# A change to a kernel

A Trainium2 kernel in Tile. Each change is traced through the code before it is run; then its result is given, and at the end why.

## The inputs

From the reference program:

~~~python
D_MODEL = 1024
BATCH = 1
SEQ = 1024
DEPTH = 1
D_MIX = D_MODEL
D_RWKV = D_MIX // 2
D_CONV = D_MIX - D_RWKV
HEAD_DIM = 64
N_RWKV_HEADS = D_RWKV // HEAD_DIM
N_CONV_GROUPS = D_CONV // HEAD_DIM
W_LORA = 32
A_LORA = 32
V_LORA = 32
G_LORA = 96
CONV_WIDTH = 31
FFN_CONV_WIDTH = 3
D_FF = 2816
GLU_COLS = 2 * D_CONV
RWKV_COLS = 3 * D_RWKV + W_LORA + A_LORA + G_LORA
COLS_FIRST = GLU_COLS + RWKV_COLS
COLS_REST = COLS_FIRST + V_LORA
RMS_EPS = 1e-6
LN_EPS = 1e-5
GN_EPS = 64e-5
kernel_name = "rwkv7_conformer_hymba_convffn_trunk"
_drawn_inputs = setup_inputs
def setup_inputs(seed: int = 0) -> dict:
    key = jax.random.key(seed)
    ks = iter(jax.random.split(key, 40))
    f32 = jnp.float32
    def nrm(shape, scale):
        return jax.random.normal(next(ks), shape, f32) * scale
    def unif(shape, lo, hi):
        return jax.random.uniform(next(ks), shape, f32, lo, hi)
    L, Lr = DEPTH, DEPTH - 1
    return {
        "x": nrm((BATCH, SEQ, D_MODEL), 1.0),
        "w_in_first": nrm((D_MODEL, COLS_FIRST), D_MODEL ** -0.5),
        "mu_first": unif((RWKV_COLS,), 0.0, 1.0),
        "w_in_rest": nrm((Lr, D_MODEL, COLS_REST), D_MODEL ** -0.5),
        "mu_rest": unif((Lr, RWKV_COLS + V_LORA), 0.0, 1.0),
        "vres_v0": nrm((Lr, D_RWKV), 0.5),
        "vres_up": nrm((Lr, V_LORA, D_RWKV), 0.1),
        "decay_w0": unif((L, D_RWKV), -6.0, 1.0),
        "decay_up": nrm((L, W_LORA, D_RWKV), 0.1),
        "iclr_a0": nrm((L, D_RWKV), 0.5),
        "iclr_up": nrm((L, A_LORA, D_RWKV), 0.1),
        "gate_up": nrm((L, G_LORA, D_RWKV), G_LORA ** -0.5),
        "k_k": 0.85 + nrm((L, D_RWKV), 0.05),
        "k_a": 1.0 + nrm((L, D_RWKV), 0.05),
        "r_k": nrm((L, N_RWKV_HEADS, HEAD_DIM), 0.1),
        "lnx_g": 1.0 + nrm((L, D_RWKV), 0.05),
        "lnx_b": nrm((L, D_RWKV), 0.01),
        "cconv_w": nrm((L, CONV_WIDTH, D_CONV), CONV_WIDTH ** -0.5),
        "cconv_b": nrm((L, D_CONV), 0.01),
        "cln_g": 1.0 + nrm((L, D_CONV), 0.05),
        "cln_b": nrm((L, D_CONV), 0.01),
        "w_out": nrm((L, D_MIX, D_MODEL), D_MIX ** -0.5),
        "norm_pre_mix": 1.0 + nrm((L, D_MODEL), 0.05),
        "norm_post_mix": 1.0 + nrm((L, D_MODEL), 0.05),
        "norm_pre_ffn": 1.0 + nrm((L, D_MODEL), 0.05),
        "norm_post_ffn": 1.0 + nrm((L, D_MODEL), 0.05),
        "ffn_up": nrm((L, D_MODEL, 2 * D_FF), D_MODEL ** -0.5),
        "ffn_conv_w": nrm((L, FFN_CONV_WIDTH, 2 * D_FF), FFN_CONV_WIDTH ** -0.5),
        "ffn_conv_b": nrm((L, 2 * D_FF), 0.01),
        "ffn_down": nrm((L, D_FF, D_MODEL), D_FF ** -0.5),
    }
def setup_inputs(seed=0):
    import zlib
    import numpy as np
    out = dict(_drawn_inputs(seed))
    spreads = {}
    factors = {'decay_up': 3.732, 'lnx_b': 8.0, 'cconv_b': 4.803, 'cln_b': 8.0, 'ffn_conv_b': 7.022}
    for name, (base, spread) in spreads.items():
        noise = np.random.default_rng([zlib.crc32(name.encode()), seed]).standard_normal(out[name].shape)
        drawn = base * np.exp(spread * noise) if base else spread * noise
        out[name] = __import__('jax').numpy.asarray(drawn.astype(out[name].dtype))
    for name, factor in factors.items():
        out[name] = (out[name] * factor).astype(out[name].dtype)
    return out
~~~

## The kernel

This version passes the check below.

~~~python
import math
from contextlib import ExitStack, contextmanager
from types import SimpleNamespace
import numpy as np
import concourse.bacc as bacc
import concourse.bass as bass
import concourse.mybir as mybir
import concourse.tile as tile
from concourse.bass_utils import run_bass_kernel_spmd
F32 = mybir.dt.float32
F32R = mybir.dt.float32r
BF16 = mybir.dt.bfloat16
AF = mybir.ActivationFunctionType
ALU = mybir.AluOpType
AX = mybir.AxisListType
PSUM = bass.MemoryType.PSUM
DRAM = bass.MemoryType.DRAM
P = 128
SEQ = 1024
D = 1024
KT = D // P
HALF = 512
QUARTER = 256
CH = 64
NCH = QUARTER // CH
NH = 8
D_RWKV = 512
D_CONV = 512
W_LORA = 32
A_LORA = 32
G_LORA = 96
CONV_W = 31
D_FF = 2816
FT = D_FF // P
GLU = 2 * D_CONV
RMS_EPS = 1e-6
LN_EPS = 1e-5
GN_EPS = 64e-5
DECAY = math.exp(-0.5)
POOL_LO = 4
WB = (2, 2, 2)
BUFS = {"rk": 4, "v": 2, "gd": 1, "pt": 6, "l8": 5, "cb": 6, "r": 3,
        "bvg": 2, "mixr": 1, "co": 6, "c": 4, "cacc": 1, "t2": 2, "ct": 1}
PRIO = {"rwkv": 1000, "norm": 200000, "conv": 300000, "proj": 400000}
PARAMS = [
    ("mu_r", 4), ("mu_k", 4), ("mu_v", 4), ("mu_wa", 1), ("mu_g", 1),
    ("k_k", 4), ("k_a", 4), ("r_k", 4), ("lnx_g", 4), ("lnx_b", 4),
    ("w0", 4), ("a0", 4), ("cb", 4), ("cln_g", 4), ("cln_b", 4),
    ("pre_mix", 8), ("pre_ffn", 8), ("cw", 4 * CONV_W),
    ("fw", 3 * 2 * FT), ("fb", 2 * FT),
]
POFF = {}
_o = 0
for _n, _c in PARAMS:
    POFF[_n] = _o
    _o += _c
NPAR = _o
CONSTS = [("ident", 128), ("blk", 128), ("mask", 65), ("scan", 256)]
COFF = {}
_o = 0
for _n, _c in CONSTS:
    COFF[_n] = (_o, _o + _c)
    _o += _c
NCONST = _o
def constants():
    c = np.zeros((P, NCONST), np.float32)
    def put(name, v):
        c[:, COFF[name][0]:COFF[name][1]] = v
    i = np.arange(P)
    put("ident", np.eye(P))
    put("blk", (i[:, None] // 64) == (i[None, :] // 64))
    put("mask", (i[:, None] % CH) <= np.arange(-1, CH)[None, :])
    put("scan", (np.arange(QUARTER) % CH != 0)[None, :])
    return c
class Trunk:
    def __init__(self, ctx, tc, a):
        self.ctx, self.tc, self.nc, self.a = ctx, tc, tc.nc, a
        self.at = dict(PRIO)
        self.n = self.nw = 0
        self.pool_lo = 0
    def nm(self, s):
        self.n += 1
        return f"{s}_{self.n}"
    @contextmanager
    def stream(self, name):
        old, self.tc.cur_priority = self.tc.cur_priority, self.at[name]
        yield
        self.at[name], self.tc.cur_priority = self.tc.cur_priority, old
    def bank(self, tag="pb"):
        return self.psum.tile([P, 512], F32, tag=tag, bufs=self.banks[tag], name=self.nm(tag))
    def tl(self, tag, shape, dt=F32):
        return self.mix.tile(shape, dt, tag=tag, bufs=BUFS[tag], name=self.nm(tag))
    def par(self, name, j, n=P):
        c = POFF[name] + j
        return self.params[:n, c:c + 1]
    def con(self, name):
        return self.const[:, COFF[name][0]:COFF[name][1]]
    def mm(self, out, lhsT, rhs, start=True, stop=True, skip=False):
        return self.nc.tensor.matmul(out, lhsT, rhs, start=start, stop=stop, skip_group_check=skip)
    def after(self, i, first):
        self.tc.add_manual_dep(
            i.ins, first.ins.name,
            mybir.DependencyInfo(mybir.DependencyClass.NoSync, mybir.DependencyReason.DATA),
            reason="the bank's first matmul clears it")
    def transpose(self, out, in_, n=P):
        self.nc.tensor.transpose(out, in_, self.con("ident")[:n, :n])
    def rstd(self, out, ssum, scale, eps, tag="var"):
        n = out.shape[1]
        v = self.small.tile([P, 8], F32, tag=tag, name=self.nm("var"))
        self.nc.vector.tensor_scalar(v[:, :n], ssum, scale, eps, ALU.mult, ALU.add)
        self.nc.gpsimd.tensor_tensor(out, v[:, :n], self.mhalf[:, :n], ALU.pow)
    def split(self, hi, lo, src, pool=False):
        self.nc.scalar.copy(hi, src)
        eng = self.nc.gpsimd if pool else self.nc.vector
        eng.tensor_tensor(lo, src, hi.bitcast(F32), ALU.subtract)
    def weight(self, src, shape):
        with self.tc.high_priority():
            raw = self.wp.tile(shape, F32, tag="wr", bufs=WB[0], name=self.nm("wr"))
            self.nc.sync.dma_start(raw, src)
            hi = self.wp.tile(shape, F32R, tag="wh", bufs=WB[1], name=self.nm("wh"))
            lo = self.wp.tile(shape, F32R, tag="wl", bufs=WB[2], name=self.nm("wl"))
            self.nw += 1
            self.split(hi, lo, raw, self.nw % 4 < self.pool_lo)
        return hi, lo
    def setup(self):
        nc, tc, ctx, a = self.nc, self.tc, self.ctx, self.a
        pool = lambda name, **kw: ctx.enter_context(tc.tile_pool(name=name, bufs=1, **kw))
        self.cp = pool("const")
        self.small = ctx.enter_context(tc.tile_pool(name="small", bufs=4))
        self.wp = ctx.enter_context(tc.tile_pool(name="wp", bufs=1))
        self.hp = ctx.enter_context(tc.tile_pool(name="hp", bufs=2 * KT))
        self.dp = pool("dram", space=DRAM)
        cp = self.cp
        self.params = cp.tile([P, NPAR], F32, name="params")
        nc.sync.dma_start(self.params, a["params"])
        self.const = cp.tile([P, NCONST], F32, name="const")
        nc.sync.dma_start(self.const, a["consts"])
        self.mhalf = cp.tile([P, 8], F32, name="mhalf")
        nc.gpsimd.memset(self.mhalf, -0.5)
        self.mixd = self.dp.tile([SEQ, D], F32, name="mixd")
        self.x1d = self.dp.tile([SEQ, D], F32, name="x1d")
        self.ssq = cp.tile([P, 8, 4], F32, name="ssq")
    def setup_mixer(self, ctx):
        nc, tc, a = self.nc, self.tc, self.a
        pool = lambda name, bufs=1: ctx.enter_context(tc.tile_pool(name=name, bufs=bufs))
        cp = pool("mconst")
        self.mix = pool("mix")
        self.psum = ctx.enter_context(tc.tile_pool(name="psum", bufs=1, space=PSUM))
        self.banks = {"pb": 2, "pn": 1, "pe": 2}
        self.xs = [self.psum.tile([P, 512], F32, name=f"xs{g}") for g in range(2)]
        self.dw = cp.tile([P, 1024], F32, name="dw")
        self.Y = self.psum.tile([P, 512], F32, name="Y")
        self.lora = cp.tile([P, 2, D_RWKV], F32, name="lora")
        nc.sync.dma_start(self.lora, a["lora"])
        n = POFF["k_k"]
        self.omu = cp.tile([P, n], F32, name="omu")
        nc.vector.tensor_scalar(self.omu, self.params[:, :n], -1.0, 1.0, ALU.mult, ALU.add)
        ka = POFF["k_a"]
        self.hw0 = cp.tile([P, 8], F32, name="hw0")
        nc.vector.tensor_scalar(self.hw0, self.params[:, POFF["w0"]:POFF["w0"] + 8], 0.5, None, ALU.mult)
        self.ka = cp.tile([P, 8], F32, name="ka")
        ka = self.params[:, POFF["k_a"]:POFF["k_a"] + 4]
        nc.vector.tensor_scalar(self.ka[:, 0:4], ka, 0.5, None, ALU.mult)
        nc.vector.tensor_scalar(self.ka[:, 4:8], ka, -0.5, 1.0, ALU.mult, ALU.add)
        cw = self.params[:, POFF["cw"]:POFF["cw"] + 4 * CONV_W]
        nc.vector.tensor_scalar(cw, cw, 0.5, None, ALU.mult)
        self.carry = cp.tile([P, n], F32, name="carry")
        self.ccarry = cp.tile([P, 4, CONV_W - 1], F32, name="ccarry")
    def channels(self, rows, gname, hs, toks):
        nc = self.nc
        n = len(rows) * P
        per = 512 // n
        for k0 in range(0, KT, per):
            ps = self.bank("pn")
            for i in range(per):
                k = k0 + i
                for t, row in enumerate(rows):
                    o = (k % 4) * P
                    self.transpose(ps[:, i * n + t * P:i * n + (t + 1) * P], row[k // 4][:, o:o + P])
            for i in range(per):
                g = self.par(gname, k0 + i)
                hi, lo = hs[k0 + i]
                pv = ps[:, i * n:(i + 1) * n]
                nc.scalar.activation(hi[:, toks], pv, AF.Copy, scale=g)
                nc.vector.scalar_tensor_tensor(lo[:, toks], pv, g, hi[:, toks].bitcast(F32), ALU.mult, ALU.subtract)
    def pairs(self, what):
        return [tuple(self.hp.tile([P, HALF], F32R, tag="h", name=self.nm(what)) for _ in range(2))
                for _ in range(KT)]
    def norm_rows(self, h, rows):
        nc = self.nc
        for t, row in enumerate(rows):
            rs = slice(h * HALF + t * P, h * HALF + (t + 1) * P)
            ss = self.small.tile([P, 4], F32, tag="ss", name=self.nm("ss"))
            for j in range(2):
                nc.sync.dma_start(row[j], self.a["x"][rs, j * 512:(j + 1) * 512])
                junk = self.tl("pt", [P, 512])
                nc.scalar.activation(junk, row[j], AF.Square, accum_out=ss[:, j:j + 1])
            nc.vector.tensor_tensor(ss[:, 2:3], ss[:, 0:1], ss[:, 1:2], ALU.add)
            self.rstd(ss[:, 3:4], ss[:, 2:3], 1.0 / D, RMS_EPS)
            for j in range(2):
                nc.scalar.activation(row[j], row[j], AF.Copy, scale=ss[:, 3:4])
    def project(self, src, m, hs):
        ps = self.bank()
        for j in range(2):
            wh, wl = self.weight(src[j], [P, 4, m])
            for kk in range(4):
                hi, lo = hs[4 * j + kk]
                first, last = j == 0 and kk == 0, j == 1 and kk == 3
                self.mm(ps[:m], wh[:, kk], hi, start=first, stop=False)
                self.mm(ps[:m], wh[:, kk], lo, start=False, stop=False)
                self.mm(ps[:m], wl[:, kk], hi, start=False, stop=last)
        return ps
    def shift(self, ps, out, mu, h, n=P):
        nc = self.nc
        m = self.params[:n, mu:mu + 1]
        with self.tc.high_priority():
            nc.scalar.activation(out, ps[:n], AF.Copy, scale=self.omu[:n, mu:mu + 1])
            if h == 1:
                nc.vector.scalar_tensor_tensor(
                    out[:, 0:1], self.carry[:n, mu:mu + 1], m, out[:, 0:1], ALU.mult, ALU.add)
            else:
                nc.vector.tensor_copy(self.carry[:n, mu:mu + 1], ps[:n, HALF - 1:HALF])
            nc.vector.scalar_tensor_tensor(
                out[:, 1:], ps[:n, :HALF - 1], m, out[:, 1:], ALU.mult, ALU.add)
    def wa_in(self, h, hs, st):
        nc = self.nc
        ps = self.project(self.a["w_wa"], 64, hs)
        wa = self.dw[0:64, 0:HALF]
        self.shift(ps, wa, POFF["mu_wa"], h, 64)
        nc.scalar.activation(wa[:W_LORA], wa[:W_LORA], AF.Tanh)
        st["wa"] = wa
    def gate_in(self, h, hs, st):
        nc = self.nc
        ps = self.project(self.a["w_g"], G_LORA, hs)
        g = self.tl("gd", [G_LORA, HALF])
        self.shift(ps, g, POFF["mu_g"], h, G_LORA)
        nc.scalar.activation(g, g, AF.Tanh, scale=0.5)
        nc.vector.tensor_scalar(g, g, 0.5, 0.5, ALU.mult, ALU.add)
        st["g"] = g
    def rkv_in(self, h, hs, st, name):
        name, pp = name
        j = "rkv".index(name)
        t = self.tl("v" if name == "v" else "rk", [P, 2, HALF])
        for l in range(2):
            i = 4 * j + 2 * pp + l
            self.shift(self.project(self.a["w_in"][i], P, hs), t[:, l], POFF["mu_r"] + i, h)
        st[name, pp] = t
    def glu_in(self, h, hs, st, i):
        nc, a = self.nc, self.a
        ps2 = self.project(a["w_in"][16 + i], P, hs)
        c = self.tl("c", [P, CONV_W - 1 + HALF])
        with self.tc.high_priority():
            nc.scalar.activation(c[:, CONV_W - 1:], ps2, AF.Tanh, scale=0.5)
        ps1 = self.project(a["w_in"][12 + i], P, hs)
        if h == 0:
            nc.gpsimd.memset(c[:, :CONV_W - 1], 0.0)
        else:
            nc.gpsimd.tensor_copy(c[:, :CONV_W - 1], self.ccarry[:, i])
        with self.tc.high_priority():
            nc.vector.scalar_tensor_tensor(c[:, CONV_W - 1:], c[:, CONV_W - 1:], 1.0, ps1, ALU.add, ALU.mult)
        if h == 0:
            nc.gpsimd.tensor_copy(self.ccarry[:, i], c[:, HALF:])
        st["c", i] = c
    def conv(self, st, i, pool=False):
        nc = self.nc
        c, co = st["c", i], self.tl("co", [P, HALF])
        st["co", i] = co
        w = lambda j: self.par("cw", i * CONV_W + j)
        nc.scalar.activation(co, c[:, :HALF], AF.Identity, scale=w(0), bias=self.par("cb", i))
        for j in range(1, CONV_W):
            if pool:
                t = self.tl("ct", [P, HALF])
                nc.scalar.activation(t, c[:, j:j + HALF], AF.Copy, scale=w(j))
                nc.gpsimd.tensor_tensor(co, co, t, ALU.add)
                continue
            nc.vector.scalar_tensor_tensor(co, c[:, j:j + HALF], w(j), co, ALU.mult, ALU.add)
    def conv_norm(self, st):
        nc = self.nc
        co = [st["co", i] for i in range(4)]
        for t in range(4):
            sl = slice(t * P, (t + 1) * P)
            ps = self.bank("pn")
            for i in range(4):
                self.transpose(ps[:, i * P:(i + 1) * P], co[i][:, sl])
            bs = self.small.tile([P, 6], F32, tag="cs", name=self.nm("bs"))
            nc.vector.bn_stats(bs, ps)
            mv = self.small.tile([P, 4], F32, tag="cs", name=self.nm("mv"))
            nc.vector.bn_aggr(mv[:, 0:2], bs)
            self.rstd(mv[:, 2:3], mv[:, 1:2], 1.0, LN_EPS, "cv")
            xn = self.tl("t2", [P, D_CONV])
            nc.vector.tensor_scalar(xn, ps, mv[:, 0:1], mv[:, 2:3], ALU.subtract, ALU.mult)
            ps = self.bank("pn")
            for i in range(4):
                self.transpose(ps[:, i * P:(i + 1) * P], xn[:, i * P:(i + 1) * P])
            for i in range(4):
                nc.scalar.activation(co[i][:, sl], ps[:, i * P:(i + 1) * P], AF.Silu,
                                     bias=self.par("cln_b", i), scale=self.par("cln_g", i))
    def elementwise(self, q, st):
        nc = self.nc
        off = (q % 2) * QUARTER
        tok = slice(off, off + QUARTER)
        w3 = lambda t: t.rearrange("p l (c t) -> p l c t", c=NCH)
        flat = lambda t: t.rearrange("p l t -> p (l t)")
        temp = lambda: self.tl("pt", [P, 2, QUARTER])
        halves = [slice(l * QUARTER, (l + 1) * QUARTER) for l in range(2)]
        w = SimpleNamespace(off=off, st=st, GD=[], bon=[], R=[], CB=[], bv=[])
        w.GE = self.small.tile([P, NCH, NH], F32, tag="GE", bufs=2, name=self.nm("GE"))
        w.AR, w.BK = (self.tl("l8", [P, 4, NCH, 2, CH]) for _ in range(2))
        kks = []
        for pp in range(2):
            k, kk = st["k", pp][:, :, tok], temp()
            ss = self.bank("pe")
            for l in range(2):
                nc.scalar.activation(kk[:, l], k[:, l], AF.Square, scale=self.par("k_k", 2 * pp + l))
            self.mm(ss, self.con("blk"), flat(kk))
            nc.vector.tensor_scalar(flat(kk), ss, 1e-24, None, ALU.max)
            kks.append(kk)
        for kk in kks:
            nc.scalar.activation(kk, kk, AF.Ln)
        for kk in kks:
            nc.scalar.activation(kk, kk, AF.Exp, scale=-0.5)
        for pp in range(2):
            r, k = (st[n, pp][:, :, tok] for n in "rk")
            ar, bk = w.AR[:, 2 * pp:2 * pp + 2], w.BK[:, 2 * pp:2 * pp + 2]
            kk, sg, aa, e = kks[pp], temp(), temp(), temp()
            wf, av = self.bank("pe"), self.bank("pe")
            for l in range(2):
                p = 2 * pp + l
                cs = slice(p * P, (p + 1) * P)
                so = halves[l]
                self.mm(wf[:, so], self.lora[:W_LORA, 0, cs], st["wa"][:W_LORA, tok])
                self.mm(av[:, so], self.lora[W_LORA:64, 0, cs], st["wa"][W_LORA:, tok])
                nc.scalar.activation(sg[:, l], wf[:, so], AF.Tanh, bias=self.hw0[:, p:p + 1], scale=0.5)
                nc.scalar.activation(aa[:, l], av[:, so], AF.Tanh, bias=self.hw0[:, 4 + p:5 + p], scale=0.5)
            nc.vector.tensor_scalar(flat(sg), flat(sg), 1.0, None, ALU.add)
            for l in range(2):
                nc.vector.tensor_tensor_scan(sg[:, l], self.con("scan"), sg[:, l], 0.0, ALU.mult, ALU.add)
                nc.vector.scalar_tensor_tensor(kk[:, l], k[:, l], self.par("k_k", 2 * pp + l), kk[:, l],
                                               ALU.mult, ALU.mult)
            nc.scalar.activation(e, sg, AF.Exp, scale=-0.5 * DECAY)
            nc.scalar.activation(sg, sg, AF.Exp, scale=0.5 * DECAY)
            nc.vector.tensor_tensor(ar[:, :, :, 0, 1:], w3(kk)[:, :, :, 1:], w3(e)[:, :, :, :CH - 1], ALU.mult)
            nc.gpsimd.tensor_copy(ar[:, :, :, 0, 0:1], w3(kk)[:, :, :, 0:1])
            nc.vector.tensor_tensor(ar[:, :, :, 1, :], w3(r), w3(e), ALU.mult)
            gd = self.small.tile([P, 2 * NCH], F32, tag="gd", bufs=4, name=self.nm("gd"))
            last = w3(e)[:, :, :, CH - 1]
            nc.scalar.copy(gd.rearrange("p (l c) -> p l c", l=2), last)
            for hd in range(2):
                nc.scalar.copy(w.GE[64:128, :, 4 * pp + hd:4 * pp + hd + 3:2],
                               last[64 * hd:64 * hd + 64].rearrange("p l c -> p c l"))
            nc.vector.scalar_tensor_tensor(flat(kk), flat(aa), 1.0, flat(kk), ALU.add, ALU.mult)
            nc.vector.scalar_tensor_tensor(bk[:, :, :, 1, :], w3(kk), -0.5, w3(sg), ALU.mult, ALU.mult)
            for l in range(2):
                p = 2 * pp + l
                nc.scalar.activation(aa[:, l], aa[:, l], AF.Identity,
                                     bias=self.ka[:, 4 + p:5 + p], scale=self.ka[:, p:p + 1])
            nc.vector.tensor_tensor(aa, aa, k, ALU.mult)
            nc.vector.tensor_tensor(bk[:, :, :, 0, :], w3(aa), w3(sg), ALU.mult)
            for l in range(2):
                nc.vector.scalar_tensor_tensor(aa[:, l], r[:, l], self.par("r_k", 2 * pp + l), aa[:, l],
                                               ALU.mult, ALU.mult)
            w.GD.append(gd)
            w.bon.append(aa)
        return w
    def scores(self, w, j):
        nc = self.nc
        AR, BK = w.AR, w.BK
        if j == 0:
            w.L = self.tl("l8", [P, NCH * NH, CH])
        Lq = w.L
        mask = lambda o: self.con("mask")[:, o:o + CH].unsqueeze(1).broadcast_to([P, 4, CH])
        for c in (2 * j, 2 * j + 1):
            CB = self.tl("cb", [P, NH, 2, CH])
            w.CB.append(CB)
            for hd in range(2):
                hp = slice(64 * hd, 64 * hd + 64)
                ps = self.bank("pe")
                for p in range(4):
                    self.mm(ps[:, p * P:(p + 1) * P], BK[hp, p, c].rearrange("p a t -> p (a t)"),
                            AR[hp, p, c].rearrange("p a t -> p (a t)"))
                pv = ps.rearrange("p (u a t) -> p u a t", u=4, a=2)
                us = slice(c * NH + hd, (c + 1) * NH, 2)
                nc.vector.tensor_tensor(Lq[:, us], pv[:, :, 0], mask(0), ALU.mult)
                nc.vector.tensor_tensor(CB[:, hd::2, 0], pv[:, :, 1], mask(1), ALU.mult)
    def keys(self, w):
        nc = self.nc
        for pp in range(2):
            bv = w.BK[:, 2 * pp:2 * pp + 2].rearrange("p l c a t -> p (l c) (a t)")
            ge = w.GD[pp].unsqueeze(2).broadcast_to([P, 2 * NCH, 2 * CH])
            nc.vector.tensor_tensor(bv, bv, ge, ALU.mult)
        for c in range(NCH):
            ps = self.bank("pe")
            for p in range(4):
                self.transpose(ps[:, p * P:(p + 1) * P], w.BK[:, p, c].rearrange("p a t -> p (a t)"))
            nc.scalar.copy(w.CB[c][:, :, 1], ps.rearrange("p (h t) -> p h t", h=NH))
        w.RT = RT = self.tl("l8", [P, NCH * NH, CH])
        nc.gpsimd.memset(RT[32:64, :, 0:32], 0.0)
        rv = RT.rearrange("p (c q d) t -> p d q c t", c=NCH, q=4)
        for hd in range(2):
            for l in range(2):
                ls = slice(2 * l, 2 * l + 2)
                nc.scalar.copy(rv[64:128, hd, ls], w.AR[64 * hd:64 * hd + 64, ls, :, 1])
    def bonus(self, w):
        nc = self.nc
        st, off = w.st, w.off
        for j in range(2):
            bo = self.bank("pe")
            b = self.tl("bvg", [P, 4, P])
            for pp in range(2):
                self.mm(bo[:, pp * 256:(pp + 1) * 256], self.con("blk"), w.bon[pp][:, :, j * P:(j + 1) * P])
            for pp in range(2):
                nc.vector.tensor_tensor(b[:, 2 * pp:2 * pp + 2],
                                        bo[:, pp * 256:(pp + 1) * 256].rearrange("p (l t) -> p l t", l=2),
                                        st["v", pp][:, :, off + j * P:off + (j + 1) * P], ALU.mult)
            w.bv.append(b)
    def inverses(self, w):
        nc = self.nc
        Lq = w.L
        Dq = self.dw.rearrange("p (i j) -> p i j", i=32)
        for b in range(2):
            s = slice(64 + 32 * b, 96 + 32 * b)
            nc.vector.transpose(Dq[s], Lq[s, :, 32 * b:32 * b + 32].rearrange("p u t -> p t u"))
        dv = Dq[64:128]
        nc.gpsimd.memset(dv.rearrange("p i j -> p (i j)")[:, ::33], 1.0)
        for j in range(1, 31):
            n = 31 - j
            tmp = self.small.tile([P, 256], F32, tag="sub", bufs=1, name=self.nm("sub"))
            tv = tmp[64:128, :n * j].rearrange("p (i c) -> p i c", i=n)
            nc.vector.tensor_tensor(tv, dv[:, j + 1:, j:j + 1].broadcast_to([64, n, j]),
                                    dv[:, j:j + 1, :j].broadcast_to([64, n, j]), ALU.mult)
            w.mark = nc.vector.tensor_tensor(dv[:, j + 1:, :j], dv[:, j + 1:, :j], tv, ALU.add)
    def merge(self, w):
        nc = self.nc
        Lq, Dq = w.L, self.dw.rearrange("p (i j) -> p i j", i=32)
        RT, tm = w.RT, Dq[32:64, 16:32]
        for b in range(2):
            s = slice(64 + 32 * b, 96 + 32 * b)
            o = slice(32 * b, 32 * b + 32)
            nc.vector.transpose(RT[o, :, o].rearrange("p u i -> p i u"), Dq[s])
        nc.vector.transpose(Lq[64:96, :, 0:32].rearrange("p u j -> p j u"), Dq[64:96].rearrange("p i j -> p j i"))
        lv = Lq.rearrange("p (c q d) t -> p d q c t", c=NCH, q=4)
        for hf in range(2):
            ps = self.bank("pe")
            for u in range(16):
                g = 16 * hf + u
                self.mm(ps[32:64, u * 32:(u + 1) * 32], Lq[64:96, g, 32:64], Lq[64:96, g, 0:32])
            nc.scalar.copy(tm, ps[32:64].rearrange("p (u t) -> p u t", u=16))
            ps = self.bank("pe")
            for u in range(16):
                g = 16 * hf + u
                self.mm(ps[0:32, u * 32:(u + 1) * 32], tm[:, u], RT[32:64, g, 32:64])
            nc.scalar.copy(RT[0:32, 16 * hf:16 * hf + 16, 32:64], ps[0:32].rearrange("p (u t) -> p u t", u=16))
            cs = slice(2 * hf, 2 * hf + 2)
            for hd in range(2):
                nc.scalar.copy(lv[64:128, hd, :, cs], w.AR[64 * hd:64 * hd + 64, :, cs, 0])
    def values(self, w, c):
        R = w.R[c]
        for g in range(2):
            ps = self.xs[g][0:64, 256:512]
            for l in range(2):
                self.transpose(ps[:, l * P:(l + 1) * P],
                               w.st["v", g][:, l, w.off + c * CH:w.off + (c + 1) * CH])
            self.nc.scalar.copy(R[0:64, 4 * g:4 * g + 4], ps.rearrange("p (h t) -> p h t", h=4))
    def recurrence(self, w, c, mixr, last):
        nc = self.nc
        Lq, RT, R, CB, Y = w.L, w.RT, w.R[c], w.CB[c], self.Y
        yr = slice(64 * (c % 2), 64 * (c % 2) + 64)
        heads = lambda t: t.rearrange("p (h t) -> p h t", t=CH)
        if not last:
            nxt = self.tl("r", [P, NH, CH])
            if c == NCH - 1:
                self.R = nxt
            else:
                w.R.append(nxt)
        first = None
        for g in range(2):
            hs = range(4 * g, 4 * g + 4)
            gs = slice(4 * g, 4 * g + 4)
            xs = self.xs[g]
            o = lambda h, b=0: slice(b + (h % 4) * CH, b + (h % 4 + 1) * CH)
            for h in hs:
                self.mm(xs[0:64, o(h)], Lq[:, c * NH + h], R[:, h])
            for h in hs:
                i = self.mm(Y[yr, h * CH:(h + 1) * CH], RT[64:128, c * NH + h], R[64:128, h],
                            start=first is None, stop=False, skip=True)
                if first is None:
                    first = i
                else:
                    self.after(i, first)
            XG = self.small.tile([P, 4, CH], F32, tag="XG", bufs=2, name=self.nm("XG"))
            nc.scalar.copy(XG[0:64], heads(xs[0:64, 0:256]))
            if not last:
                nc.gpsimd.tensor_tensor(XG[64:128], R[64:128, gs],
                                        w.GE[64:128, c, gs].unsqueeze(2).broadcast_to([64, 4, CH]), ALU.mult)
            for h in hs:
                self.mm(xs[64:128, o(h)], RT[0:64, c * NH + h], XG[0:64, h % 4])
            nc.scalar.copy(R[64:128, gs], heads(xs[64:128, 0:256]))
            if not last:
                for h in hs:
                    self.mm(xs[64:128, o(h, 256)], CB[:, h, 1], R[:, h])
                nc.vector.tensor_tensor(nxt[64:128, gs], heads(xs[64:128, 256:512]), XG[64:128], ALU.add)
            for h in hs:
                self.mm(Y[yr, h * CH:(h + 1) * CH], CB[:, h, 0], R[:, h], start=False, stop=True, skip=True)
        if c % 2:
            o = w.off + (c - 1) * CH
            nc.scalar.copy(mixr[:, :, o:o + P], Y.rearrange("p (a t) -> p a t", a=4))
    def finish(self, w, j, mixr):
        nc = self.nc
        ts = slice(w.off + j * P, w.off + (j + 1) * P)
        ms = mixr[:, :, ts]
        y = ms.rearrange("p a (b t) -> p a b t", b=2)
        y2 = self.bank("pe").rearrange("p (a b t) -> p a b t", a=4, b=2)
        s = self.small.tile([P, 3, 4, 2], F32, tag="gn", name=self.nm("gn"), bufs=3)
        bc = lambda t: t.unsqueeze(3).broadcast_to([P, 4, 2, CH])
        f8 = lambda t: t.rearrange("p a b -> p (a b)")
        nc.vector.tensor_reduce(s[:, 0], y, AX.X, ALU.add)
        nc.vector.tensor_scalar(s[:, 0], s[:, 0], -1.0 / CH, None, ALU.mult)
        nc.vector.tensor_tensor(y, y, bc(s[:, 0]), ALU.add)
        nc.scalar.activation(y2, y, AF.Square)
        nc.vector.tensor_reduce(s[:, 1], y2, AX.X, ALU.add)
        self.rstd(f8(s[:, 2]), f8(s[:, 1]), 1.0 / CH, GN_EPS, "gv")
        nc.vector.tensor_tensor(y, y, bc(s[:, 2]), ALU.mult)
        ps, gp = self.bank("pe"), self.bank("pe")
        for p in range(4):
            o = slice(p * P, (p + 1) * P)
            self.transpose(ps[:, o], ms[:, p])
        for p in range(4):
            o = slice(p * P, (p + 1) * P)
            self.mm(gp[:, o], self.lora[:G_LORA, 1, o], w.st["g"][:, ts])
        for p in range(4):
            nc.scalar.activation(ms[:, p], ps[:, p * P:(p + 1) * P], AF.Identity,
                                 bias=self.par("lnx_b", p), scale=self.par("lnx_g", p))
        nc.vector.tensor_tensor(ms, ms, w.bv[j], ALU.add)
        nc.vector.tensor_tensor(ms, ms, gp.rearrange("p (a t) -> p a t", a=4), ALU.mult)
    def rows_project(self, acts, src, nk, tags, evac):
        for ch in range(2):
            pss = [self.bank(t) for t in tags]
            for k in range(nk):
                wh, wl = self.weight(src[ch, k], [P, 512])
                hi, lo = acts[k]
                for t in range(4):
                    s = slice(t * P, (t + 1) * P)
                    self.mm(pss[t], hi[:, s], wh, start=k == 0, stop=False)
                    self.mm(pss[t], hi[:, s], wl, start=False, stop=False)
                    self.mm(pss[t], lo[:, s], wh, start=False, stop=k == nk - 1)
            for t in range(4):
                evac(t, ch, pss[t])
    def w_out(self, h, mixr, co):
        nc = self.nc
        if h == 0:
            acts = self.pairs("m")
        else:
            acts = []
            for tags in (("l8", "l8"), ("l8", "l8")):
                two = [self.tl(n, [P, 4, HALF], F32R) for n in tags]
                acts += [tuple(b[:, k] for b in two) for k in range(4)]
        for k in range(KT):
            self.split(*acts[k], mixr[:, k] if k < 4 else co[k - 4])
        def evac(ch, pss):
            for b, ps in enumerate(pss):
                o = self.tl("t2", [P, 512])
                with self.tc.high_priority():
                    nc.vector.tensor_copy(o, ps)
                    for t in range(2):
                        tt = 4 * h + 2 * b + t
                        c = slice(t * 256, (t + 1) * 256)
                        nc.scalar.activation(ps[:, c], ps[:, c], AF.Square, accum_out=self.ssq[:, tt, ch:ch + 1])
                r = h * HALF + b * 256
                nc.sync.dma_start(
                    self.mixd[r:r + 256, ch * 256:(ch + 1) * 256].rearrange("(t p) c -> p t c", t=2),
                    o.rearrange("p (t c) -> p t c", t=2))
        for ch in range(4):
            pss = [self.bank(), self.bank()]
            first = [None, None]
            for k2 in range(KT // 2):
                wh, wl = self.weight(self.a["w_out"][ch, k2], [P, 2, 256])
                for kk in range(2):
                    k = 2 * k2 + kk
                    hi, lo = acts[k]
                    for t in range(4):
                        s = slice(t * P, (t + 1) * P)
                        out = pss[t // 2][:, (t % 2) * 256:(t % 2 + 1) * 256]
                        start = k == 0 and t % 2 == 0
                        i = self.mm(out, hi[:, s], wh[:, kk], start=start, stop=False, skip=True)
                        if start:
                            first = i
                        elif k == 0:
                            self.after(i, first)
                        self.mm(out, hi[:, s], wl[:, kk], start=False, stop=False, skip=True)
                        self.mm(out, lo[:, s], wh[:, kk], start=False, stop=k == KT - 1, skip=True)
            evac(ch, pss)
    def setup_ffn(self, ctx):
        nc, tc = self.nc, self.tc
        pool = lambda name, bufs=1: ctx.enter_context(tc.tile_pool(name=name, bufs=bufs))
        cp = pool("fconst")
        self.psum = ctx.enter_context(tc.tile_pool(name="psum2", bufs=1, space=PSUM))
        self.banks = {"pb": 6, "pn": 2}
        self.rowp = pool("rowp")
        self.ap = pool("actp", 2 * FT)
        self.hbp = pool("hbp", 4)
        self.f2p = pool("f2p", 5)
        self.post_mix, self.post_ffn = (cp.tile([P, D], F32, name=n) for n in ("post_mix", "post_ffn"))
        nc.sync.dma_start(self.post_mix, self.a["post_mix"].broadcast_to([P, D]))
        nc.sync.dma_start(self.post_ffn, self.a["post_ffn"].broadcast_to([P, D]))
        self.fcarry = cp.tile([P, 2 * FT, 2], F32, name="fcarry")
        self.fss = cp.tile([P, 8, 2], F32, name="fss")
    def row(self, tag, n):
        return self.rowp.tile([P, D], F32, tag=tag, bufs=n, name=self.nm(tag))
    def norm_ffn(self, h, row, post):
        nc = self.nc
        hs = self.pairs("f")
        for tp in range(2):
            rows = []
            for t in range(2):
                tt = 4 * h + 2 * tp + t
                rs = slice(tt * P, (tt + 1) * P)
                m, x = row(), row()
                nc.sync.dma_start(m, self.mixd[rs])
                nc.sync.dma_start(x, self.a["x"][rs])
                s = self.small.tile([P, 4], F32, tag="ss", name=self.nm("ss"))
                nc.vector.tensor_reduce(s[:, 0:1], self.ssq[:, tt], AX.X, ALU.add)
                self.rstd(s[:, 1:2], s[:, 0:1], 1.0 / D, RMS_EPS)
                nc.vector.scalar_tensor_tensor(m, m, s[:, 1:2], post, ALU.mult, ALU.mult)
                nc.vector.tensor_tensor(x, x, m, ALU.add)
                nc.sync.dma_start(self.x1d[rs], x)
                nc.scalar.activation(m, x, AF.Square, accum_out=s[:, 2:3])
                self.rstd(s[:, 3:4], s[:, 2:3], 1.0 / D, RMS_EPS)
                nc.scalar.activation(m, x, AF.Copy, scale=s[:, 3:4])
                rows.append((m[:, :512], m[:, 512:]))
            self.channels(rows, "pre_ffn", hs, slice(tp * 256, (tp + 1) * 256))
        return hs
    def ffn_up(self, h, hs):
        nc, a = self.nc, self.a
        acts = []
        for i in range(FT):
            accs = []
            for br in range(2):
                ch = br * FT + i
                ps = self.project(a["ffn_up"][ch], P, hs)
                hb = self.hbp.tile([P, 2 + HALF], F32, tag="hb", name=self.nm("hb"))
                with self.tc.high_priority():
                    nc.scalar.copy(hb[:, 2:], ps)
                if h == 0:
                    nc.gpsimd.memset(hb[:, :2], 0.0)
                    nc.gpsimd.tensor_copy(self.fcarry[:, ch], hb[:, HALF:])
                else:
                    nc.gpsimd.tensor_copy(hb[:, :2], self.fcarry[:, ch])
                acc = self.f2p.tile([P, HALF], F32, tag="f2", name=self.nm("acc"))
                w = lambda j: self.par("fw", j * 2 * FT + ch)
                if br == 0:
                    nc.vector.tensor_scalar(acc, hb[:, :HALF], w(0), self.par("fb", ch), ALU.mult, ALU.add)
                    for j in (1, 2):
                        nc.vector.scalar_tensor_tensor(acc, hb[:, j:j + HALF], w(j), acc, ALU.mult, ALU.add)
                else:
                    tmp = self.f2p.tile([P, HALF], F32, tag="f2", name=self.nm("tmp"))
                    nc.gpsimd.tensor_scalar(acc, hb[:, :HALF], w(0), self.par("fb", ch), ALU.mult, ALU.add)
                    for j in (1, 2):
                        nc.gpsimd.tensor_scalar(tmp, hb[:, j:j + HALF], w(j), None, ALU.mult)
                        nc.gpsimd.tensor_tensor(acc, acc, tmp, ALU.add)
                accs.append(acc)
            nc.scalar.activation(accs[0], accs[0], AF.Gelu_apprx_tanh)
            nc.vector.tensor_tensor(accs[0], accs[0], accs[1], ALU.mult)
            hi = self.ap.tile([P, HALF], F32R, tag="act", name=self.nm("ahi"))
            lo = self.ap.tile([P, HALF], F32R, tag="act", name=self.nm("alo"))
            self.split(hi, lo, accs[0])
            acts.append((hi, lo))
        return acts
    def ffn_down(self, h, acts):
        nc = self.nc
        rows = [None] * 4
        def evac(t, ch, ps):
            tt = 4 * h + t
            rs = slice(tt * P, (tt + 1) * P)
            if ch == 0:
                rows[t] = self.row("row", 5)
            f = rows[t]
            cs = slice(ch * 512, (ch + 1) * 512)
            with self.tc.high_priority():
                nc.vector.tensor_copy(f[:, cs], ps)
                nc.scalar.activation(ps, ps, AF.Square, accum_out=self.fss[:, tt, ch:ch + 1])
            if ch == 0:
                return
            s = self.small.tile([P, 2], F32, tag="ss", name=self.nm("ss"))
            nc.vector.tensor_tensor(s[:, 0:1], self.fss[:, tt, 0:1], self.fss[:, tt, 1:2], ALU.add)
            self.rstd(s[:, 1:2], s[:, 0:1], 1.0 / D, RMS_EPS)
            x = self.row("row", 5)
            nc.sync.dma_start(x, self.x1d[rs])
            nc.vector.scalar_tensor_tensor(f, f, s[:, 1:2], self.post_ffn, ALU.mult, ALU.mult)
            nc.vector.tensor_tensor(x, x, f, ALU.add)
            nc.sync.dma_start(self.a["out"][rs], x)
        self.rows_project(acts, self.a["ffn_down"], FT, ("pb",) * 4, evac)
    def run(self):
        self.setup()
        sts = [{}, {}]
        with ExitStack() as ctx:
            self.setup_mixer(ctx)
            self.pool_lo = POOL_LO
            h0 = self.mixer(sts)
            self.pool_lo = 0
        with ExitStack() as ctx:
            self.setup_ffn(ctx)
            acts = self.ffn_up(0, h0)
            h1 = self.norm_ffn(1, lambda: self.row("nrow", 4), self.post_mix)
            self.ffn_down(0, acts)
            acts = self.ffn_up(1, h1)
            self.ffn_down(1, acts)
    def mixer(self, sts):
        nc = self.nc
        W = [None] * 4
        mixes = [None] * 2
        def project(h, hs, names):
            with self.stream("proj"):
                for n in names.split():
                    if n == "w":
                        self.wa_in(h, hs, sts[h])
                    elif n == "g":
                        self.gate_in(h, hs, sts[h])
                    elif n[0] == "u":
                        self.glu_in(h, hs, sts[h], int(n[1]))
                    else:
                        self.rkv_in(h, hs, sts[h], (n[0], int(n[1])))
        def elementwise(q):
            with self.stream("rwkv"):
                W[q] = self.elementwise(q, sts[q // 2])
        def chunk(q, c):
            with self.stream("rwkv"):
                if c == 0:
                    W[q].R.append(self.R)
                self.values(W[q], c)
                self.recurrence(W[q], c, mixes[q // 2], q == 3 and c == NCH - 1)
        def step(fn, q, *args):
            if q < 4:
                with self.stream("rwkv"):
                    fn(W[q], *args)
        def prepare(q):
            c = lambda i: chunk(q - 1, i) if q else None
            f = lambda i: step(self.finish, q - 1, i, mixes[(q - 1) // 2]) if q else None
            c(0)
            step(self.scores, q, 0)
            c(1)
            c(2)
            f(0)
            step(self.scores, q, 1)
            c(3)
            if q != 2:
                step(self.bonus, q)
            step(self.inverses, q)
            step(self.keys, q)
            f(1)
        def conv(h, tiles, q=None):
            if q is None:
                with self.stream("conv"):
                    for i in tiles:
                        self.conv(sts[h], i, True)
                return
            with self.stream("conv"), self.tc.issue_after(W[q].mark.ins):
                for i in tiles:
                    self.conv(sts[h], i)
        def conv_norm(h):
            with self.stream("conv"):
                self.conv_norm(sts[h])
        def channels(rows, hs):
            with self.stream("norm"):
                self.channels(rows, "pre_mix", hs, slice(0, HALF))
        cut = lambda t: (t[:, :512], t[:, 512:])
        with self.stream("norm"):
            two = [self.tl("l8", [P, 2, D]) for _ in range(2)]
            rows = [cut(two[t // 2][:, t % 2]) for t in range(4)]
            self.norm_rows(0, rows)
        hs = self.pairs("h")
        channels(rows, hs)
        self.R = self.tl("r", [P, NH, CH])
        nc.vector.memset(self.R[64:128], 0.0)
        project(0, hs, "k0 k1 w r0 r1")
        with self.stream("norm"):
            two = self.tl("mixr", [P, 2, D])
            rows = [cut(two[:, t]) for t in range(2)]
            rows += [cut(self.tl("cb", [P, D])), tuple(self.tl("co", [P, 512]) for _ in range(2))]
            self.norm_rows(1, rows)
        elementwise(0)
        project(0, hs, "v0 v1 g")
        prepare(0)
        elementwise(1)
        step(self.merge, 0)
        project(0, hs, "u0 u1")
        conv(0, (0, 1), 0)
        project(0, hs, "u2 u3")
        hs = self.pairs("h")
        channels(rows, hs)
        mixes[0] = self.tl("mixr", [P, 4, HALF])
        prepare(1)
        project(1, hs, "k0 k1 w r0 r1")
        elementwise(2)
        step(self.merge, 1)
        conv(0, (2, 3), 1)
        conv_norm(0)
        project(1, hs, "u0 u1 u2 u3")
        prepare(2)
        project(1, hs, "v0 v1 g")
        step(self.bonus, 2)
        elementwise(3)
        step(self.merge, 2)
        conv(1, (2, 3))
        conv(1, (0, 1), 2)
        with self.stream("proj"):
            self.w_out(0, mixes[0], [sts[0]["co", i] for i in range(4)])
        mixes[1] = self.tl("mixr", [P, 4, HALF])
        prepare(3)
        step(self.merge, 3)
        conv_norm(1)
        with self.stream("norm"):
            post = self.tl("rk", [P, D])
            nc.sync.dma_start(post, self.a["post_mix"].broadcast_to([P, D]))
            h0 = self.norm_ffn(0, lambda: self.tl("rk", [P, D]), post)
        prepare(4)
        with self.stream("proj"):
            self.w_out(1, mixes[1], [sts[1]["co", i] for i in range(4)])
        return h0
def pack(ins):
    f = lambda n: np.asarray(ins[n], np.float32)
    out = {}
    out["x"] = f("x").reshape(SEQ, D)
    w = f("w_in_first")
    def kmajor(cols):
        m = cols.shape[1]
        return np.ascontiguousarray(cols.reshape(2, 4, P, m).transpose(0, 2, 1, 3))
    q0 = GLU
    starts = [q0 + i * P for i in range(12)] + [i * P for i in range(8)]
    out["w_in"] = np.stack([kmajor(w[:, s:s + P]) for s in starts])
    o3 = q0 + 3 * D_RWKV
    out["w_wa"] = kmajor(w[:, o3:o3 + W_LORA + A_LORA])
    out["w_g"] = kmajor(w[:, o3 + W_LORA + A_LORA:])
    lora = np.zeros((P, 2, D_RWKV), np.float32)
    lora[:W_LORA, 0] = f("decay_up")[0]
    lora[W_LORA:W_LORA + A_LORA, 0] = f("iclr_up")[0]
    lora[:G_LORA, 1] = f("gate_up")[0]
    out["lora"] = lora
    def rows(m, nk):
        return np.ascontiguousarray(m.reshape(nk, P, 2, 512).transpose(2, 0, 1, 3))
    out["w_out"] = np.ascontiguousarray(
        f("w_out")[0].reshape(KT // 2, 2, P, 4, 256).transpose(3, 0, 2, 1, 4))
    out["ffn_down"] = rows(f("ffn_down")[0], FT)
    up = f("ffn_up")[0]
    out["ffn_up"] = np.ascontiguousarray(up.reshape(2, 4, P, 2 * FT, P).transpose(3, 0, 2, 1, 4))
    mu = f("mu_first")
    def pad(v):
        r = np.zeros(P, np.float32)
        r[:v.size] = v
        return r
    o = 3 * D_RWKV
    vals = {
        "mu_r": mu[:512], "mu_k": mu[512:1024], "mu_v": mu[1024:1536],
        "mu_wa": pad(mu[o:o + 64]), "mu_g": pad(mu[o + 64:]),
        "k_k": f("k_k")[0], "k_a": f("k_a")[0], "r_k": f("r_k")[0].reshape(-1),
        "lnx_g": f("lnx_g")[0], "lnx_b": f("lnx_b")[0], "w0": f("decay_w0")[0], "a0": f("iclr_a0")[0],
        "cb": f("cconv_b")[0], "cln_g": f("cln_g")[0], "cln_b": f("cln_b")[0],
        "pre_mix": f("norm_pre_mix")[0], "pre_ffn": f("norm_pre_ffn")[0],
        "cw": f("cconv_w")[0].reshape(CONV_W, 4, P).transpose(1, 0, 2).reshape(-1),
        "fw": f("ffn_conv_w")[0].reshape(-1), "fb": f("ffn_conv_b")[0],
    }
    out["params"] = np.ascontiguousarray(
        np.concatenate([vals[n].reshape(c, P) for n, c in PARAMS]).T)
    out["consts"] = constants()
    out["post_mix"] = f("norm_post_mix")
    out["post_ffn"] = f("norm_post_ffn")
    return out
def build(nc, arrays):
    a = {n: nc.dram_tensor(n, v.shape, F32, kind="ExternalInput").ap() for n, v in arrays.items()}
    a["out"] = nc.dram_tensor("out", (SEQ, D), F32, kind="ExternalOutput").ap()
    with tile.TileContext(nc, schedule_with_timeline_sim=True) as tc, ExitStack() as ctx:
        Trunk(ctx, tc, a).run()
def kernel(**inputs):
    arrays = pack(inputs)
    nc = bacc.Bacc("TRN2", target_bir_lowering=False, num_devices=1)
    build(nc, arrays)
    res = run_bass_kernel_spmd(nc, [arrays], core_ids=[0])
    return np.asarray(res.results[0]["out"]).reshape(np.shape(inputs["x"]))
~~~

## The check

Each version is built for the chip and then run in the instruction-level simulator with its race detector on. The run must end, and the outputs must be finite and agree with the reference within bounds. A version can fail by a data race, a semaphore race, a deadlock, NaN or inf, wrong values, a read of memory that it has not written, or a refusal by the build. The simulator fills memory that was never written with NaN and refuses most reads of bytes that still belong to an earlier tile. Tile gives a tile its slot at its first write; tiles of one tag take their slots in the order in which the code first writes them, while other ready work may be reordered; a deadlock over slots is found when the kernel is built.

## Change 1, to the kernel above

~~~diff
--- before.py
+++ after.py
@@ -39,8 +39,8 @@
 DECAY = math.exp(-0.5)
 POOL_LO = 4
 WB = (2, 2, 2)
-BUFS = {"rk": 4, "v": 2, "gd": 1, "pt": 6, "l8": 5, "cb": 6, "r": 3,
-        "bvg": 2, "mixr": 1, "co": 6, "c": 4, "cacc": 1, "t2": 2, "ct": 1}
+BUFS = {"rk": 4, "v": 2, "gd": 1, "pt": 6, "l8": 5, "ca": 8, "ck": 5, "r": 3,
+        "bvg": 2, "mixr": 1, "co": 5, "c": 4, "cacc": 1, "t2": 2, "ct": 1}
 PRIO = {"rwkv": 1000, "norm": 200000, "conv": 300000, "proj": 400000}
 PARAMS = [
     ("mu_r", 4), ("mu_k", 4), ("mu_v", 4), ("mu_wa", 1), ("mu_g", 1),
@@ -303,7 +303,7 @@
         flat = lambda t: t.rearrange("p l t -> p (l t)")
         temp = lambda: self.tl("pt", [P, 2, QUARTER])
         halves = [slice(l * QUARTER, (l + 1) * QUARTER) for l in range(2)]
-        w = SimpleNamespace(off=off, st=st, GD=[], bon=[], R=[], CB=[], bv=[])
+        w = SimpleNamespace(off=off, st=st, GD=[], bon=[], R=[], CA=[], CK=[], bv=[])
         w.GE = self.small.tile([P, NCH, NH], F32, tag="GE", bufs=2, name=self.nm("GE"))
         w.AR, w.BK = (self.tl("l8", [P, 4, NCH, 2, CH]) for _ in range(2))
         kks = []
@@ -370,8 +370,8 @@
         Lq = w.L
         mask = lambda o: self.con("mask")[:, o:o + CH].unsqueeze(1).broadcast_to([P, 4, CH])
         for c in (2 * j, 2 * j + 1):
-            CB = self.tl("cb", [P, NH, 2, CH])
-            w.CB.append(CB)
+            CA = self.tl("ca", [P, NH, CH])
+            w.CA.append(CA)
             for hd in range(2):
                 hp = slice(64 * hd, 64 * hd + 64)
                 ps = self.bank("pe")
@@ -381,7 +381,7 @@
                 pv = ps.rearrange("p (u a t) -> p u a t", u=4, a=2)
                 us = slice(c * NH + hd, (c + 1) * NH, 2)
                 nc.vector.tensor_tensor(Lq[:, us], pv[:, :, 0], mask(0), ALU.mult)
-                nc.vector.tensor_tensor(CB[:, hd::2, 0], pv[:, :, 1], mask(1), ALU.mult)
+                nc.vector.tensor_tensor(CA[:, hd::2], pv[:, :, 1], mask(1), ALU.mult)
     def keys(self, w):
         nc = self.nc
         for pp in range(2):
@@ -392,7 +392,9 @@
             ps = self.bank("pe")
             for p in range(4):
                 self.transpose(ps[:, p * P:(p + 1) * P], w.BK[:, p, c].rearrange("p a t -> p (a t)"))
-            nc.scalar.copy(w.CB[c][:, :, 1], ps.rearrange("p (h t) -> p h t", h=NH))
+            CK = self.tl("ck", [P, NH, CH])
+            w.CK.append(CK)
+            nc.scalar.copy(CK, ps.rearrange("p (h t) -> p h t", h=NH))
         w.RT = RT = self.tl("l8", [P, NCH * NH, CH])
         nc.gpsimd.memset(RT[32:64, :, 0:32], 0.0)
         rv = RT.rearrange("p (c q d) t -> p d q c t", c=NCH, q=4)
@@ -463,7 +465,7 @@
             self.nc.scalar.copy(R[0:64, 4 * g:4 * g + 4], ps.rearrange("p (h t) -> p h t", h=4))
     def recurrence(self, w, c, mixr, last):
         nc = self.nc
-        Lq, RT, R, CB, Y = w.L, w.RT, w.R[c], w.CB[c], self.Y
+        Lq, RT, R, CA, CK, Y = w.L, w.RT, w.R[c], w.CA[c], w.CK[c], self.Y
         yr = slice(64 * (c % 2), 64 * (c % 2) + 64)
         heads = lambda t: t.rearrange("p (h t) -> p h t", t=CH)
         if not last:
@@ -497,10 +499,10 @@
             nc.scalar.copy(R[64:128, gs], heads(xs[64:128, 0:256]))
             if not last:
                 for h in hs:
-                    self.mm(xs[64:128, o(h, 256)], CB[:, h, 1], R[:, h])
+                    self.mm(xs[64:128, o(h, 256)], CK[:, h], R[:, h])
                 nc.vector.tensor_tensor(nxt[64:128, gs], heads(xs[64:128, 256:512]), XG[64:128], ALU.add)
             for h in hs:
-                self.mm(Y[yr, h * CH:(h + 1) * CH], CB[:, h, 0], R[:, h], start=False, stop=True, skip=True)
+                self.mm(Y[yr, h * CH:(h + 1) * CH], CA[:, h], R[:, h], start=False, stop=True, skip=True)
         if c % 2:
             o = w.off + (c - 1) * CH
             nc.scalar.copy(mixr[:, :, o:o + P], Y.rearrange("p (a t) -> p a t", a=4))
@@ -737,14 +739,14 @@
             f = lambda i: step(self.finish, q - 1, i, mixes[(q - 1) // 2]) if q else None
             c(0)
             step(self.scores, q, 0)
+            step(self.scores, q, 1)
             c(1)
-            c(2)
-            f(0)
-            step(self.scores, q, 1)
-            c(3)
             if q != 2:
                 step(self.bonus, q)
             step(self.inverses, q)
+            c(2)
+            f(0)
+            c(3)
             step(self.keys, q)
             f(1)
         def conv(h, tiles, q=None):
@@ -775,7 +777,7 @@
         with self.stream("norm"):
             two = self.tl("mixr", [P, 2, D])
             rows = [cut(two[:, t]) for t in range(2)]
-            rows += [cut(self.tl("cb", [P, D])), tuple(self.tl("co", [P, 512]) for _ in range(2))]
+            rows += [tuple(self.tl(n, [P, 512]) for _ in range(2)) for n in ("ck", "co")]
             self.norm_rows(1, rows)
         elementwise(0)
         project(0, hs, "v0 v1 g")
~~~

### Trace

**Step 1. The hunks.**
- `BUFS`: tag `cb` (6 slots) goes; `ca` gets 8, `ck` gets 5, and `co` drops from 6 to 5.
- `elementwise`: the list `CB` becomes `CA` and `CK`.
- `scores`: the tile is now `CA`, [P, 8, 64], written from `pv[:, :, 1]` under mask(1).
- `keys`: a new `CK`, [P, 8, 64], is allocated per chunk and filled from a `pe` bank.
- `recurrence`: the operands are `CK[:, h]` and `CA[:, h]`.
- `prepare`: the order becomes c(0), scores 0, scores 1, c(1), bonus, inverses, c(2), f(0), c(3), keys, f(1).
- `mixer`: the last two row pairs of half 1 use `ck` and `co`, two [P, 512] tiles each.

**Step 2. Space.** Before, `cb` took 6 × 4096 = 24576 B and `co` took 6 × 2048 = 12288 B, 36864 B in all. After, `ca` takes 16384 B, `ck` 10240 B and `co` 10240 B, again 36864 B. The pool does not grow. No `self.tl("cb", ...)` remains; `self.par("cb", i)` looks up a parameter, not a buffer tag.

**Step 3. Names and operands.** `CA[:, hd::2]` selects 4 heads of 64 on 128 partitions, the shape of `pv[:, :, 1]`. hd = 0 and 1 together write all 8 heads. `CK` is written whole from `ps` viewed as [P, 8, 64]. Matmul operands `CA[:, h]` and `CK[:, h]` are [128, 64] in SBUF with a contiguous row. `keys(q)` runs in `prepare(q)`, while `w.CK[c]` is read in `prepare(q + 1)`, so the list holds four entries by then. The bytes are written before they are read.

**Step 4. Slots of `ca`.** At `prepare(1)`, four tiles of quarter 0 are live and four of quarter 1 are requested, total 8. All fit, even before c(0) frees one.

**Step 5. Slots of `ck` at the first trip.** The rows of half 1 hold two slots until `channels(rows, hs)`. `keys(0)` asks for four, so 2 + 4 = 6 against 5. Does the fourth CK ever get its slot? Two of the five holders, the row tiles, are released by `channels(rows, hs)`, later in code. That call needs the `h` slots, freed when `project(0, hs, "u2 u3")` ends, plus the `pn` bank. The projections use `pb`, the weight tags and the first four `c` slots. None of these waits for CK 3, so the wait resolves late but does resolve. In later quarters the previous four CKs are spent by c(3), which precedes `keys`.

**Step 6. Slots of `co`.** Rows take 2, conv(0, (0, 1)) takes 2, and the rows are gone before conv(0, (2, 3)). Half 0 then holds 4. `conv(1, (2, 3))` gets the fifth slot and its second tile waits for a split in `w_out(0, ...)`. That split needs `mixes[0]` and `conv_norm(0)`, neither of which needs a half-1 convolution. No cycle forms through `co` itself.

**Step 7. Slots of `l8`.** Per quarter these are AR, BK, L and RT. When `keys(1)` writes RT, the tiles AR1, BK1, L1 and one of L0/RT0 fit beside it, because c(3) of quarter 0 is already placed before `keys`. L1 takes AR0's slot after `merge(0)`. This closes without a cycle.

**Step 8. The moved `inverses`.** It writes `dw[64:128]`. `merge(0)` reads that region before `prepare(1)` in code, so the tracked write-after-read orders it. `wa` is in partitions 0–63 and columns 0–511, while `tm` is in partitions 32–63 and columns 512–1023. They are disjoint.

**Step 9. The moved `bonus`: tag `bvg`.** It has 2 slots. `bonus(0)` fills both with `w.bv[0]` and `w.bv[1]` of quarter 0. Their only reader is in `finish`: `nc.vector.tensor_tensor(ms, ms, w.bv[j], ALU.add)`. f(0) releases slot 0 and f(1) releases slot 1, both in `prepare(1)`.

In `prepare(1)`, q = 1 passes `if q != 2`, so `bonus(1)` runs, now ahead of c(2) and f(0). Its tile b for j = 0 needs f(0) of quarter 0, and its tile b for j = 1 needs f(1).

**Step 10. What `bonus(1)` holds meanwhile.** Each j starts with `bo = self.bank("pe")`, and the matmuls write `bo` from `w.bon`, with no need of b. `bo` is released only after `nc.vector.tensor_tensor(b[:, 2 * pp:2 * pp + 2], bo...)`. `self.banks` gives `pe` 2 banks. So bo for j = 0 takes one bank and waits for f(0), and bo for j = 1 takes the other and waits for f(1).

Can f(0) run with no free `pe` bank? `finish` opens with `y2 = self.bank("pe")`, first written by `nc.scalar.activation(y2, y, AF.Square)`. The mean, square, normalisation and transposes all precede the bv add; y2 and then `ps` both need `pe`.

Can y2 be given its bank ahead of bo? Tiles of one tag are first written in code order, and both bo tiles stand before y2. Priorities cannot reverse that.

**Step 11. Was the wait already present before?** In the old order f(0) stood before `bonus(1)`, so slot 0 of `bvg` was free by then. b for j = 0 could be written and its bank released. Only bo for j = 1 was stuck, waiting for f(1). One bank remained: each `keys` transpose bank, then y2, `ps` and `gp` of f(1) could pass through it one after another. `ps` is released by the activations into `ms`, before the multiply with `gp`, and the bv add does not need `gp`. Moving f(0) behind `bonus` turns one stuck bank into two.

**Step 12. Other exits.** Could quarter 0's bv be released in another way? No other reader exists, and `finish` is the only consumer. Could b use a third slot? `"bvg": 2` is unchanged. c(2) and c(3) use `xs` and `Y` rather than `pe`, so they go on but free nothing. The cycle is closed: y2 of f(0) → bank of bo(1, 0) → b(1, 0) → `bvg` slot of bv(0, 0) → the add in f(0) → y2.

**Step 13. Weighing.** The space, shapes, `ca`, `ck`, `co`, `l8` and `dw` questions close. The `pe`/`bvg` cycle depends on no timing, because it follows from code order and slot counts. It is met while the build assigns slots for `prepare(1)`, before any simulation. The forecast is a deadlock over slots found at build.

Verdict before the run: it deadlocks (chance of passing: 3 in 100).

### Result

The version deadlocked.

~~~text
DeadlockException: Deadlock detected!
Tile bvg_375_1947 (needed by I-1950, InstTensorTensor from kernel.py::414) is waiting for a slot of tag 'bvg' of pool 'mix' (bufs=2); all of that tag's slots are held by bvg_203_1009, bvg_205_1015.
Tile pe_411_2108 (needed by I-2113, InstActivation from kernel.py::521) is waiting for a slot of tag 'pe' of pool 'psum' (bufs=2); all of that tag's slots are held by pe_374_1946, pe_376_1952.
Tile rk_999_5582 (needed by I-5583, InstDMACopy from kernel.py::815) is waiting for a slot of tag 'rk' of pool 'mix' (bufs=4); all of that tag's slots are held by rk_433_2256, rk_448_2337, rk_470_2459, rk_485_2540.
Tile co_779_4208 (needed by I-4209, InstActivation from kernel.py::269) is waiting for a slot of tag 'co' of pool 'mix' (bufs=5); all of that tag's slots are held by co_298_1475, co_299_1507, co_523_2789, co_524_2821, co_748_4116.
Tile v_683_3731 (needed by I-3769, InstActivation from kernel.py::217) is waiting for a slot of tag 'v' of pool 'mix' (bufs=2); all of that tag's slots are held by v_151_742, v_166_823.
Tile pb_699_3813 (needed by I-3820, InstMatmult from kernel.py::99) is waiting for a slot of tag 'pb' of pool 'psum' (bufs=2); all of that tag's slots are held by pb_684_3732, pb_691_3772.
Tile wh_708_3856 (needed by I-3858, InstTensorCopy from kernel.py::113) is waiting for a slot of tag 'wh' of pool 'wp' (bufs=2); all of that tag's slots are held by wh_701_3816, wh_704_3834.
Tile wr_714_3894 (needed by I-3895, InstDMACopy from kernel.py::119) is waiting for a slot of tag 'wr' of pool 'wp' (bufs=2); all of that tag's slots are held by wr_707_3854, wr_710_3872.
Tile ct_781_4213 (needed by I-4214, InstActivation from kernel.py::273) is waiting for a slot of tag 'ct' of pool 'mix' (bufs=1); all of that tag's slots are held by ct_780_4210.
If the tiles on a line above must be live at the same time, raise bufs= for their tag or give some of them another tag.
  line 877, in kernel: build(nc, arrays)
[cut]
~~~

## Trying a fix

Steps 9 to 12 found it: bvg_375 waits on bvg_203 and bvg_205, while pe_374 and pe_376 block pe_411, the `y2` of f(0). The repair must put `bonus` behind f(0) again; its early position is incidental to the split and the early `inverses`.

~~~diff
--- before.py
+++ after.py
@@ -742,10 +742,10 @@
             step(self.scores, q, 1)
             c(1)
-            if q != 2:
-                step(self.bonus, q)
             step(self.inverses, q)
             c(2)
             f(0)
             c(3)
+            if q != 2:
+                step(self.bonus, q)
             step(self.keys, q)
             f(1)
~~~

With f(0) first, the j = 0 product of `bonus` finds a `bvg` slot. Only the j = 1 bank waits for f(1); `keys`, then `y2` and `ps`, pass through the other bank. No buffer grows. A hidden wait could lie in the five `ck` or `co` slots, but the early rows and `w_out(0, ...)` release them without needing the waiting tiles. The early `inverses` touches only ordered `dw` bytes, so passing is likely. Chance of passing: 88 in 100.

The patched version passed the check.

The run confirms that `bonus` behind f(0) cures the fault for the check; the patched version was not run on a chip. It gives up only the early place of `bonus`, and keeps the tile split and the early `inverses`. The "must put" before the patch is too strong: a third `bvg` slot would also let the first bank go, if the pool has room. The call `step(self.bonus, 2)` already follows both `finish` calls of `prepare(2)`.

## Why change 1 failed

The given rule decides: tiles of one tag are first written in code order, so `y2` cannot pass the two `bo` tiles whatever the priorities are. Before the change, f(0) stood ahead of `bonus`, so only the second `bo` could wait for f(1) and one bank stayed usable. The other waiting lines are likely consequences of the stalled quarter.

On a chip. The build stops while the instructions are being ordered, so no program exists and nothing reaches a chip.

The trace in hindsight. The forecast was right, and by the true cause; steps 9 to 11 decided it.

Step 12 contains a false phrase: c(2) and c(3) "go on but free nothing". They are the last readers of `w.CA[2]`, `w.CK[2]`, `w.CA[3]` and `w.CK[3]`, and c(3) also ends the use of `w.L` and `w.RT`. What they do not free is any `pe` or `bvg` slot, so the conclusion stands.

The questions of steps 4 to 8 on `ca`, `ck`, `co`, `l8` and `dw` are settled for this check by the patched version, which keeps those counts and the early `inverses`.

To carry over. When a call that fills a tag is moved ahead of the calls that free the previous fill, count the slots of every other tag it holds while it waits, and check whether the freeing calls need those same slots.
